# A change to a kernel

A Trainium2 kernel in Tile. Each change is traced through the code before it is run; then its result is given, and at the end why.

## The inputs

From the reference program:

~~~python
D_MODEL = 2048
BATCH = 1
SEQ = 256
DEPTH = 2
GRID_W = 64
HEAD_DIM = 128
N_HEADS = 16
N_KV = 4
GROUP = N_HEADS // N_KV
Q_WIDTH = N_HEADS * HEAD_DIM
KV_WIDTH = N_KV * HEAD_DIM
AXIS_DIM = HEAD_DIM // 2
ROPE_THETA = 10000.0
Q_BLOCK = 128
N_FOURIER_GROUPS = 4
FOURIER_GROUP_DIM = 256
F_WIDTH = N_FOURIER_GROUPS * FOURIER_GROUP_DIM
IN_WIDTH = Q_WIDTH + 2 * KV_WIDTH + F_WIDTH
N_BRANCHES = 2
MEM_TOKENS = 256
X_HEADS = 4
X_HEAD_DIM = 128
X_WIDTH = X_HEADS * X_HEAD_DIM
D_FF = 5632
CONV_WIDTH = 3
EPS = 1e-6
kernel_name = "hybrid_gqa_fourier_memxattn_convffn_encoder"
_drawn_inputs = setup_inputs
def setup_inputs(seed: int = 0) -> dict:
    key = jax.random.key(seed)
    ks = jax.random.split(key, 24)
    L = DEPTH
    def dense(k, shape, fan_in):
        return jax.random.normal(k, shape, jnp.float32) * (fan_in ** -0.5)
    def gain(k, shape):
        return 1.0 + 0.02 * jax.random.normal(k, shape, jnp.float32)
    return {
        'x': jax.random.normal(ks[0], (BATCH, SEQ, D_MODEL), jnp.float32),
        'mem': jax.random.normal(ks[1], (BATCH, MEM_TOKENS, D_MODEL), jnp.float32),
        'mix_pre_g': gain(ks[2], (L, D_MODEL)),
        'w_in': dense(ks[3], (L, D_MODEL, IN_WIDTH), D_MODEL),
        'q_norm_g': gain(ks[4], (L, HEAD_DIM)),
        'k_norm_g': gain(ks[5], (L, HEAD_DIM)),
        'w_attn_o': dense(ks[6], (L, Q_WIDTH, D_MODEL), Q_WIDTH),
        'w_four_o': dense(ks[7], (L, F_WIDTH, D_MODEL), F_WIDTH),
        'w_gate': dense(ks[8], (L, D_MODEL, N_BRANCHES * D_MODEL), D_MODEL),
        'b_gate': 0.01 * jax.random.normal(ks[9], (L, N_BRANCHES * D_MODEL), jnp.float32),
        'w_mix_o': dense(ks[10], (L, D_MODEL, D_MODEL), D_MODEL),
        'mix_post_g': gain(ks[11], (L, D_MODEL)),
        'xa_pre_g': gain(ks[12], (L, D_MODEL)),
        'mem_norm_g': gain(ks[13], (L, D_MODEL)),
        'w_xq': dense(ks[14], (L, D_MODEL, X_WIDTH), D_MODEL),
        'w_xkv': dense(ks[15], (L, D_MODEL, 2 * X_WIDTH), D_MODEL),
        'w_xo': dense(ks[16], (L, X_WIDTH, D_MODEL), X_WIDTH),
        'xa_post_g': gain(ks[17], (L, D_MODEL)),
        'ffn_pre_g': gain(ks[18], (L, D_MODEL)),
        'w_up': dense(ks[19], (L, D_MODEL, 2 * D_FF), D_MODEL),
        'conv_w': dense(ks[20], (L, CONV_WIDTH, 2 * D_FF), CONV_WIDTH),
        'conv_b': 0.01 * jax.random.normal(ks[21], (L, 2 * D_FF), jnp.float32),
        'w_down': dense(ks[22], (L, D_FF, D_MODEL), D_FF),
        'ffn_post_g': gain(ks[23], (L, D_MODEL)),
    }
def setup_inputs(seed=0):
    import zlib
    import numpy as np
    out = dict(_drawn_inputs(seed))
    spreads = {}
    factors = {'q_norm_g': 8.0,
     'k_norm_g': 8.0,
     'b_gate': 8.0,
     'mix_post_g': 2.939,
     'xa_pre_g': 3.614,
     'xa_post_g': 3.38,
     'ffn_pre_g': 2.933,
     'conv_b': 6.088,
     'ffn_post_g': 4.243}
    for name, (base, spread) in spreads.items():
        noise = np.random.default_rng([zlib.crc32(name.encode()), seed]).standard_normal(out[name].shape)
        drawn = base * np.exp(spread * noise) if base else spread * noise
        out[name] = __import__('jax').numpy.asarray(drawn.astype(out[name].dtype))
    for name, factor in factors.items():
        out[name] = (out[name] * factor).astype(out[name].dtype)
    return out
~~~

## The kernel

This version passes the check below.

~~~python
from contextlib import ExitStack
import numpy as np
import concourse.bass as bass
import concourse.tile as tile
from concourse import mybir
from concourse._compat import with_exitstack
F32 = mybir.dt.float32
F32R = mybir.dt.float32r
AF = mybir.ActivationFunctionType
ALU = mybir.AluOpType
AX = mybir.AxisListType
PSUM = bass.MemoryType.PSUM
P = 128
D = 2048
T = 256
L = 2
KT = D // P
NH = 16
NKV = 4
GRP = NH // NKV
DFF = 5632
NQ = 4
QK = DFF // P // NQ
EPS = 1e-6
UW = 2048
HW = 1024
O_MIXPRE, O_MIXPOST, O_XAPRE, O_MEMG, O_XAPOST, O_FFNPRE, O_FFNPOST = range(0, 112, 16)
O_BG, O_CW0, O_CW1, O_CW2, O_CB, O_QG, O_KG, NPAR = 112, 144, 232, 320, 408, 496, 497, 498
C_ID, C_COS, C_SIN, NCON = 0, 128, 384, 640
C_T1, C_CC, C_SC, NDFT = 0, 512, 1024, 1536
@with_exitstack
def encoder(ctx: ExitStack, tc: tile.TileContext, t, out):
    nc = tc.nc
    def pool(name, bufs=1, **kw):
        return ctx.enter_context(tc.tile_pool(name=name, bufs=bufs, **kw))
    cp = pool("const")
    big = pool("big")
    wp = pool("weights", 2)
    t1 = pool("tmp1", 5)
    t2 = pool("tmp2", 5)
    sm = pool("small", 4)
    ps_mm = pool("ps_mm", 4, space=PSUM)
    ps_sc = pool("ps_sc", 2, space=PSUM)
    ps_pt = pool("ps_pt", 1, space=PSUM)
    ps_pv = pool("ps_pv", 1, space=PSUM)
    ones = cp.tile([P, P], F32, tag="ones", name="ones")
    nc.vector.memset(ones, 1.0)
    eps_t = cp.tile([P, 1], F32, tag="eps", name="eps_t")
    nc.vector.memset(eps_t, EPS)
    zero_t = cp.tile([P, 2], F32, tag="zero", name="zero_t")
    nc.vector.memset(zero_t, 0.0)
    con = cp.tile([P, NCON], F32, tag="con", name="con")
    ident = con[:, C_ID : C_ID + P]
    cos_t = con[:, C_COS : C_COS + T]
    sin_t = con[:, C_SIN : C_SIN + T]
    pars = [cp.tile([P, NPAR], F32, tag=f"par{l}", name=f"par{l}") for l in range(L)]
    X = big.tile([P, KT, T], F32, tag="X", name="X")
    def load_x(k, n):
        nc.sync.dma_start(X[:, k : k + n], t["x"][:, k * T : (k + n) * T].rearrange("p (k n) -> p k n", k=n))
    def tmp1(name, dt=F32):
        return t1.tile([P, T], dt, tag="t1", name=name)
    def tmp2(name, dt=F32):
        return t2.tile([P, 2, T], dt, tag="t2", name=name)
    def psum(name):
        return ps_mm.tile([P, 512], F32, tag="mm", name=name)
    def psum_pv(name):
        return ps_pv.tile([P, 512], F32, tag="pv", name=name)
    def psum_pt(name):
        return ps_pt.tile([P, 512], F32, tag="pt", name=name)
    def load(src, n=UW, loads=1):
        w = wp.tile([P, UW], F32, tag="w32", name="w32")
        m = n // loads
        for c in range(0, n, m):
            nc.sync.dma_start(w[:, c : c + m], src[:, c : c + m])
        return w
    class Unit:
        def __init__(self, src, n=UW, w=None):
            self.n = n
            self.w = load(src, n) if w is None else w
            self.parts = []
        def split(self, pieces=None):
            for c in range(HW * len(self.parts), self.n, HW):
                if pieces == 0:
                    break
                pieces = pieces and pieces - 1
                m = min(HW, self.n - c)
                hi = wp.tile([P, HW], F32R, tag="whi", name="whi", bufs=4)
                nc.scalar.copy(hi[:, :m], self.w[:, c : c + m])
                lo = wp.tile([P, HW], F32R, tag="wlo", name="wlo", bufs=4)
                nc.vector.tensor_sub(lo[:, :m], self.w[:, c : c + m], hi[:, :m].bitcast(F32))
                self.parts.append((hi, lo))
        def __call__(self, col, width=P):
            hi, lo = self.parts[col // HW]
            c = col % HW
            return hi[:, c : c + width], lo[:, c : c + width]
    def unit(src, n=UW):
        w = Unit(src, n)
        w.split()
        return w
    def block(ps, w, col, a, first, last):
        hi, lo = w(col)
        nc.tensor.matmul(ps, hi, a, start=first, stop=False, skip_group_check=True)
        nc.tensor.matmul(ps[:, :T], lo, a[:, 0:T], start=False, stop=last, skip_group_check=True)
    def block_merged(ps, w, col, a, first, last):
        hi, lo = w(col)
        for i, (x, y) in enumerate(((hi, a[:, :T]), (hi, a[:, T:]), (lo, a[:, :T]))):
            nc.tensor.matmul(ps[:, :T], x, y, start=first and i == 0, stop=last and i == 2)
    def flat(a, kt):
        return a[:, kt].rearrange("p s n -> p (s n)")
    def ws_chunk(src, A, nkt, name="ws", blk=block, between=None):
        w = unit(src, nkt * P)
        ps = psum(name)
        for k in range(nkt):
            blk(ps, w, k * P, flat(A, k), k == 0, k == nkt - 1)
            if k == 8 and between is not None:
                between()
        return ps
    def ko_ws(src, A, dst):
        w = Unit(src[0])
        w.split(1)
        yield
        w.split()
        yield
        pss = [psum(f"ko{j}") for j in range(4)]
        for g in range(4):
            ahead = unit(src[g + 1]) if g < 3 else None
            yield
            for k in range(4):
                kt = 4 * g + k
                for j in range(4):
                    block_merged(pss[j], w, k * 512 + j * P, flat(A, kt), kt == 0, kt == KT - 1)
            w = ahead
            if g == 3:
                for j in range(4):
                    nc.scalar.copy(dst[j], pss[j][:, :T])
            yield
    def ko_as(src, A, pss, w0=None):
        w = Unit(src[0], w=w0)
        w.split(1)
        yield
        w.split()
        yield
        pss += [psum(f"as{j}") for j in range(2)]
        for g in range(4):
            ahead = unit(src[g + 1]) if g < 3 else None
            yield
            for k in range(4):
                kt = 4 * g + k
                hi, lo = w(k * 512, 512)
                for j in range(2):
                    ah = A[:, kt, 0, j * P : (j + 1) * P]
                    al = A[:, kt, 1, j * P : (j + 1) * P]
                    nc.tensor.matmul(pss[j], ah, hi, start=kt == 0, stop=False)
                    nc.tensor.matmul(pss[j], ah, lo, start=False, stop=False)
                    nc.tensor.matmul(pss[j], al, hi, start=False, stop=kt == KT - 1)
            w = ahead
            yield
    def run(gen):
        for _ in gen:
            pass
    def merge(ps, dst):
        b = tmp1("half")
        nc.scalar.copy(b, ps[:, T : 2 * T])
        nc.vector.tensor_add(dst, ps[:, :T], b)
    def split(src, dst):
        nc.scalar.copy(dst[:, 0], src)
        nc.vector.tensor_sub(dst[:, 1], src, dst[:, 0].bitcast(F32))
    def scaled_split(src, gain, dst):
        nc.scalar.activation(dst[:, 0], src, AF.Copy, scale=gain)
        return nc.vector.scalar_tensor_tensor(
            out=dst[:, 1], in0=src, scalar=gain, in1=dst[:, 0].bitcast(F32), op0=ALU.mult, op1=ALU.subtract
        )
    class Sums:
        def __init__(self, name, ps, ahead):
            self.acc = sm.tile([P, 2, T], F32, tag="acc", name=name, bufs=2)
            self.ps = ps
            self.ahead = ahead
            self.n = self.seen = 0
            self.waiting = []
        def add(self, src):
            pair = len(src.shape) == 3
            if self.n < 2 and not (self.n and pair):
                sq = self.acc if pair else self.acc[:, self.n]
            else:
                sq = tmp2("sq") if pair else tmp1("sq1")
            nc.scalar.activation(sq, src, AF.Square)
            if 1 < self.n < self.ahead:
                acc = self.acc if pair else self.acc[:, self.n % 2]
                nc.gpsimd.tensor_add(acc, acc, sq)
            self.n += 2 if pair else 1
            if self.n == self.ahead:
                nc.gpsimd.tensor_add(self.acc[:, 0], self.acc[:, 0], self.acc[:, 1])
                self.waiting.append((self.acc[:, 0], self.n))
            elif self.n > self.ahead:
                self.waiting += [(sq[:, 0], 1), (sq[:, 1], 1)] if pair else [(sq, 1)]
        def flush(self):
            if self.seen == 0 and self.waiting:
                nc.tensor.matmul(self.ps[:, 0:2], ones, zero_t, start=True, stop=False, skip_group_check=True)
            for a, n in self.waiting:
                self.seen += n
                for j in range(2):
                    nc.tensor.matmul(
                        self.ps[:, j : j + 1],
                        a[:, j * P : (j + 1) * P],
                        ones[:, 0:1],
                        start=False,
                        stop=self.seen == KT,
                        skip_group_check=True,
                    )
            self.waiting = []
    def rstd(ps):
        s = sm.tile([P, 2], F32, tag="std_t", name="std_t")
        root = nc.scalar.activation(s, ps[:, 0:2], AF.Sqrt, scale=1.0 / D, bias=eps_t)
        r = sm.tile([P, 2], F32, tag="rstd_t", name="rstd_t")
        nc.vector.reciprocal(r, s)
        return r, root
    def spread(r, ps):
        n = r.shape[1]
        for j in range(n):
            dg = sm.tile([P, P], F32, tag="dg", name="dg", bufs=2)
            i = nc.vector.tensor_scalar_mul(dg, ident, r[:, j : j + 1])
            nc.tensor.matmul(ps[:, j * P : (j + 1) * P], ones, dg, start=True, stop=True, skip_group_check=True)
        return i
    def rsqrt(v, name):
        shape = list(v.shape)
        r = sm.tile(shape, F32, tag=f"{name}_r", name="r", bufs=1)
        nc.scalar.activation(r, v, AF.Sqrt)
        nc.vector.reciprocal(r, r)
        a = sm.tile(shape, F32, tag=f"{name}_a", name="a", bufs=1)
        nc.vector.scalar_tensor_tensor(out=a, in0=v, scalar=-0.5, in1=r, op0=ALU.mult, op1=ALU.mult)
        nc.vector.tensor_mul(a, a, r)
        nc.vector.scalar_tensor_tensor(out=r, in0=a, scalar=1.5, in1=r, op0=ALU.add, op1=ALU.mult)
        return r
    def sqrt_ahead(src):
        j = sm.tile([P, 1], F32, tag="junk", name="junk")
        nc.scalar.activation(j, src, AF.Sqrt)
    class Pre:
        def __init__(self, sums):
            self.sums = sums
        def tokens(self, eps=False):
            self.sums.flush()
            self.t, _ = rstd(self.sums.ps)
            if eps:
                self.et = sm.tile([P, 2], F32, tag="et", name="et", bufs=2)
                nc.vector.tensor_scalar(
                    self.et, self.sums.ps[:, 0:2], EPS / D, EPS * EPS, op0=ALU.mult, op1=ALU.add
                )
        def everywhere(self):
            ps = self.sums.ps
            spread(self.t, ps[:, T:])
            self.b = sm.tile([P, T], F32, tag="rb", name="rb", bufs=1)
            nc.scalar.copy(self.b, ps[:, T:])
    def post_pre(y, ysum, gains, A, feed, fill=None):
        if fill is not None:
            next(fill)
        if feed is not None:
            next(feed)
        ysum.flush()
        ps = ysum.ps
        rt, root = rstd(ps)
        diag = spread(rt, ps[:, T:])
        if fill is not None:
            next(fill)
        if A is not None:
            sums = Sums("acc_pre", psum_pt("ps_pre"), KT)
        R = ps[:, T:]
        for k in range(0, KT, 2):
            for i in range(2 if k == 0 and A is not None else 1):
                kk = slice(i, i + 1) if k == 0 and A is not None else slice(k, k + 2)
                m = kk.stop - kk.start
                d = tmp2("dx")
                nc.vector.tensor_mul(d[:, :m], y[:, kk], R[:, None, :].to_broadcast([P, m, T]))
                on_pool = k > 0 if A is not None else k % 8 != 2 and k != 14
                (nc.gpsimd if on_pool else nc.vector).tensor_add(X[:, kk], X[:, kk], d[:, :m])
                if k == 0 and i == 0:
                    R = tmp1("rb_post")
                    nc.scalar.copy(R, ps[:, T:])
                if A is not None:
                    for c in range(kk.start, kk.stop):
                        lo = scaled_split(X[:, c], gains[c], A[:, c])
                        if c == 0 or c % 4 == 1 or c % 4 == 3:
                            with tc.issue_after(lo.ins):
                                next(feed)
            if A is not None:
                if k >= 4:
                    sums.add(X[:, k - 4 : k - 2])
                if k == 6 and fill is not None:
                    run(fill)
            else:
                nc.sync.dma_start(out[:, k * T : (k + 2) * T].rearrange("p (k n) -> p k n", k=2), X[:, k : k + 2])
        if A is not None:
            for k in (KT - 4, KT - 2):
                sums.add(X[:, k : k + 2])
        return None if A is None else Pre(sums)
    def att_scores(q, k, qs):
        sc = ps_sc.tile([P, 2, T], F32, tag="sc", name="sc")
        for j in range(2):
            nc.tensor.matmul(sc[:, j], q[:, j * P : (j + 1) * P], k, start=True, stop=True)
        mx = sm.tile([P, 2], F32, tag="mx", name="mx")
        nc.vector.tensor_reduce(mx, sc, axis=AX.X, op=ALU.max)
        nb = sm.tile([P, 2], F32, tag="nb", name="nb")
        nc.vector.scalar_tensor_tensor(out=nb, in0=mx, scalar=-1.0, in1=qs, op0=ALU.mult, op1=ALU.mult)
        e = tmp2("e")
        su = sm.tile([P, 2], F32, tag="su", name="su")
        for j in range(2):
            nc.scalar.activation(
                e[:, j], sc[:, j], AF.Exp, scale=qs[:, j : j + 1], bias=nb[:, j : j + 1], accum_out=su[:, j : j + 1]
            )
        ri = sm.tile([P, 2], F32, tag="ri", name="ri")
        nc.vector.reciprocal(ri, su)
        for j in range(2):
            nc.vector.tensor_scalar_mul(e[:, j], e[:, j], ri[:, j : j + 1])
        return e
    def att_out(h, e, v, o):
        pt = psum_pt("pt").rearrange("p (k n) -> p k n", k=2)
        for kt in range(2):
            for j in range(2):
                nc.tensor.transpose(pt[:, kt, j * P : (j + 1) * P], e[:, j, kt * P : (kt + 1) * P], ident)
        et = tmp2("et")
        nc.scalar.copy(et, pt)
        pv = psum_pv("pv")
        for kt in range(2):
            nc.tensor.matmul(pv[:, :T], v(kt), et[:, kt], start=kt == 0, stop=kt == 1)
        nc.scalar.copy(o[:, h, 0], pv[:, :T])
        nc.vector.tensor_sub(o[:, h, 1], pv[:, :T], o[:, h, 0].bitcast(F32))
    def gains_of(p_, g0):
        return [p_[:, g0 + k : g0 + k + 1] for k in range(KT)]
    def operand(name):
        return big.tile([P, KT, 2, T], F32R, tag="A", name=name)
    sqrt_ahead(eps_t)
    par = pars[0]
    nc.sync.dma_start(par[:, :O_MIXPOST], t["par"][0][:, :O_MIXPOST])
    load_x(0, 2)
    w0 = load(t["w_vu"][0, 0, 0], loads=2)
    load_x(2, 2)
    nc.sync.dma_start(par[:, O_MIXPOST:], t["par"][0][:, O_MIXPOST:])
    A = operand("A_mix")
    pss_v = []
    feed = ko_as(t["w_vu"][0, 0], A, pss_v, w0)
    gains = gains_of(par, O_MIXPRE)
    sums = Sums("acc_x", psum_pt("ps_pre"), KT)
    for k in range(KT):
        if k % 4 == 0 and k < 12:
            load_x(k + 4, 4)
        scaled_split(X[:, k], gains[k], A[:, k])
        if k == 1:
            next(feed)
            next(feed)
        if k % 2:
            sums.add(X[:, k - 1 : k + 1])
            next(feed)
    nc.sync.dma_start(con, t["con"])
    pre = Pre(sums)
    for l in range(1, L):
        nc.sync.dma_start(pars[l], t["par"][l])
    rm_b = rm_t = None
    for l in range(L):
        qkvu = big.tile([P, 32, T], F32, tag="C", name="qkvu")
        q_r, k_r = qkvu[:, 0:16], qkvu[:, 16:20]
        v_s = qkvu[:, 20:24].rearrange("p (k a) n -> p k (a n)", k=2)
        u_s = qkvu[:, 24:32].rearrange("p (k a) n -> p k (a n)", k=2)
        hb = sm.tile([P, 2 * KT], F32, tag="hb", name="hb", bufs=1)
        nc.vector.tensor_scalar_mul(hb, par[:, O_BG : O_BG + 2 * KT], 0.5)
        def token_major(pss, dst):
            for j in range(2):
                nc.scalar.activation(dst(j), pss[j], AF.Copy, scale=pre.t[:, j : j + 1])
        pss = []
        feed = ko_as(t["w_vu"][l, 1], A, pss)
        for _ in range(4):
            next(feed)
        pre.tokens(True)
        token_major(pss_v, lambda j: v_s[:, j])
        run(feed)
        token_major(pss, lambda j: u_s[:, j, 0:512])
        pss = []
        run(ko_as(t["w_vu"][l, 2], A, pss))
        pre.everywhere()
        token_major(pss, lambda j: u_s[:, j, 512:1024])
        def rope(raw, g, dst):
            x2 = tmp2("x2")
            for a, b in ((0, 32), (32, 0), (64, 96), (96, 64)):
                nc.scalar.activation(x2[a : a + 32], raw[b : b + 32], AF.Copy, scale=par[b : b + 32, g : g + 1])
            nc.vector.scalar_tensor_tensor(
                out=dst, in0=raw, scalar=par[:, g : g + 1], in1=cos_t[:, None, :].to_broadcast([P, 2, T]),
                op0=ALU.mult, op1=ALU.mult,
            )
            nc.vector.tensor_mul(x2, x2, sin_t[:, None, :].to_broadcast([P, 2, T]))
            nc.vector.tensor_add(dst, dst, x2)
        def heads(w, i, n, g, dst):
            raw = tmp2("raw")
            for j in range(2):
                merge(ws_chunk(w[j], A, KT, name="qk"), raw[:, j])
                if j == 0:
                    yield
            sq = tmp2("hsq")
            nc.scalar.activation(sq, raw, AF.Square)
            rope(raw, g, dst)
            yield
            ps = psum_pv("ps_h")
            for a in range(2):
                for j in range(2):
                    nc.tensor.matmul(
                        ps[:, 2 * a + j : 2 * a + j + 1],
                        sq[:, a, j * P : (j + 1) * P],
                        ones[:, 0:1],
                        start=True,
                        stop=True,
                    )
            nc.vector.scalar_tensor_tensor(
                out=n[:, i : i + 2],
                in0=ps[:, 0:4].rearrange("p (a j) -> p a j", a=2),
                scalar=1.0 / P,
                in1=pre.et[:, None, :].to_broadcast([P, 2, 2]),
                op0=ALU.mult,
                op1=ALU.add,
            )
        kn = sm.tile([P, NKV, 2], F32, tag="kn", name="kn", bufs=1)
        qs = sm.tile([P, NH, 2], F32, tag="qs", name="qs", bufs=1)
        pairs = [(j, kn, O_KG, k_r, 0) for j in range(0, NKV, 2)] + [(j, qs, O_QG, q_r, NKV) for j in range(0, NH, 2)]
        before = None
        for j, n, g, dst, w0 in pairs:
            this = heads([t["w_qk"][l, w0 + j + i] for i in range(2)], j, n, g, dst[:, j : j + 2])
            next(this)
            if before is not None:
                run(before)
            next(this)
            before = this
            if n is qs and j == 0:
                kn = rsqrt(kn, "kn")
            if n is qs and j in (2, 4):
                i = j - 2
                ps = psum_pt("ps_kn")
                spread(kn[:, i : i + 2].rearrange("p a j -> p (a j)"), ps)
                kk = k_r[:, i : i + 2]
                nc.vector.tensor_mul(kk, kk, ps.rearrange("p (a n) -> p a n", a=2))
        dft = wp.tile([P, UW], F32, tag="w32", name="dft")
        nc.sync.dma_start(dft[:, :NDFT], t["dft"])
        dft_s = dft[:, C_T1 : C_T1 + 2 * T].rearrange("p (k n) -> p k n", k=2)
        dft_c = dft[:, C_CC : C_CC + 2 * T].rearrange("p (k n) -> p k n", k=2)
        dft_n = dft[:, C_SC : C_SC + 2 * T].rearrange("p (k n) -> p k n", k=2)
        F = big.tile([P, 8, 2, T], F32R, tag="F", name="F")
        def tokens(g):
            ab = tmp2("ab")
            ps = psum("dft1")
            for c in range(2):
                for k in range(2):
                    nc.tensor.matmul(
                        ps[:, c * T : (c + 1) * T],
                        u_s[:, k, (2 * g + c) * P : (2 * g + c + 1) * P],
                        dft_s[:, k],
                        start=k == 0,
                        stop=k == 1,
                    )
            nc.scalar.copy(ab.rearrange("p a n -> p (a n)"), ps)
            return ab
        def channels(g, ab):
            for m in range(2):
                ps = psum("dft2")
                for lo, hi, tab2 in ((0, 129, dft_c), (129, 256, dft_n)):
                    for k in range(2):
                        nc.tensor.matmul(
                            ps[:, lo:hi],
                            tab2[:, k, m * P : (m + 1) * P],
                            ab[:, k, lo:hi],
                            start=k == 0,
                            stop=k == 1,
                        )
                even = tmp1("even")
                nc.scalar.copy(even[:, :129], ps[:, :129])
                f = tmp1("f")
                nc.vector.tensor_sub(f[:, 1:128], even[:, 1:128], ps[:, 129:256])
                nc.vector.tensor_add(f[:, 255:128:-1], even[:, 1:128], ps[:, 129:256])
                nc.vector.tensor_copy(f[:, 0:129:128], even[:, 0:129:128])
                split(f, F[:, 2 * g + m])
        ab = [tokens(0)]
        run(before)
        for g in range(1, 4):
            ab.append(tokens(g))
            channels(g - 1, ab[g - 1])
        qs = rsqrt(qs, "qs")
        nc.vector.tensor_scalar_mul(qs, qs, float(P) ** -0.5)
        channels(3, ab[3])
        O = big.tile([P, NH, 2, T], F32R, tag="B", name="O")
        e = [None] * (NH + 1)
        for h in range(NH + 1):
            if h < NH:
                e[h] = att_scores(q_r[:, h], k_r[:, h // GRP], qs[:, h])
            if h:
                j = (h - 1) // GRP
                att_out(h - 1, e[h - 1], lambda kt, j=j: v_s[:, kt, j * P : (j + 1) * P], O)
        M = big.tile([P, KT, 2, T], F32R, tag="C", name="M")
        fw = None
        for c in range(KT):
            gate = []
            for b in range(2):
                g = tmp1("gate")
                merge(ws_chunk(t["w_g"][l, 2 * c + b], A, KT, name="g"), g)
                nc.vector.tensor_mul(g, g, pre.b)
                gate.append(g)
                nc.scalar.activation(g, g, AF.Tanh, scale=0.5, bias=hb[:, b * KT + c : b * KT + c + 1])
            if c % 2 == 0:
                fw = unit(t["w_fo"][l, c // 2])
            ps = psum("f")
            for k in range(8):
                block(ps, fw, (c % 2) * 1024 + k * P, flat(F, k), k == 0, k == 7)
            f = tmp1("fo")
            merge(ps, f)
            nc.vector.scalar_tensor_tensor(out=gate[1], in0=gate[1], scalar=1.0, in1=f, op0=ALU.add, op1=ALU.mult)
            a = tmp1("ao")
            merge(ws_chunk(t["w_ao"][l, c], O, KT, name="a"), a)
            nc.vector.scalar_tensor_tensor(out=gate[0], in0=gate[0], scalar=1.0, in1=a, op0=ALU.add, op1=ALU.mult)
            nc.vector.tensor_add(gate[0], gate[0], gate[1])
            scaled_split(gate[0], 0.5, M[:, c])
        def projected(src, A_in, nkt, per, g_post, between=None):
            y = big.tile([P, KT, T], F32, tag="F", name="y")
            ysum = Sums("acc_y", psum_pv("ps_post"), KT - 4 if per > 1 else KT - 2)
            gains = gains_of(par, g_post)
            raw = None
            for c0 in range(0, KT, per):
                w = unit(src[c0 // per], per * nkt * P)
                for i in range(per):
                    c = c0 + i
                    ps = psum("y")
                    whole = per > 1 or c == KT - 1
                    for k in range(nkt):
                        (block_merged if whole else block)(
                            ps, w, (i * nkt + k) * P, flat(A_in, k), k == 0, k == nkt - 1
                        )
                        if c == KT - 1 and k == 8:
                            ysum.flush()
                    if whole:
                        ysum.add(ps[:, :T])
                        nc.vector.tensor_scalar_mul(y[:, c], ps[:, :T], gains[c])
                    else:
                        if raw is None:
                            raw = tmp2("yraw")
                        r = raw[:, c % 2]
                        merge(ps, r)
                        nc.scalar.activation(y[:, c], r, AF.Copy, scale=gains[c])
                        if c == KT - 2:
                            ysum.add(r)
                        elif c % 2:
                            ysum.add(raw)
                            raw = None
                    if c == 1:
                        sqrt_ahead(ysum.acc[:, 0, 0:1])
                    if between is not None:
                        between(c)
            return y, ysum
        MA = big.tile([P, KT, 2, T], F32R, tag="B", name="MA")
        msum = Sums("acc_m", psum_pt("ps_m"), KT) if l == 0 else None
        held = []
        def memory(c, MA, p_, msum=None):
            if c % 2 == 0:
                m = tmp2("m")
                nc.sync.dma_start(m, t["mem"][:, c * T : (c + 2) * T].rearrange("p (k n) -> p k n", k=2))
                held[:] = [m]
                if msum is not None:
                    msum.add(m)
            scaled_split(held[0][:, c % 2], p_[:, O_MEMG + c : O_MEMG + c + 1], MA[:, c])
        y, ysum = projected(t["w_mo"][l], M, KT, 1, O_MIXPOST, lambda c: memory(c, MA, par, msum))
        if l == 0:
            ps = msum.ps
            msum.flush()
            r, _ = rstd(ps)
            rm_t = cp.tile([P, 2], F32, tag="rm_t", name="rm_t")
            nc.vector.tensor_copy(rm_t, r)
            spread(rm_t, ps[:, T:])
            rm_b = cp.tile([P, T], F32, tag="rm_b", name="rm_b")
            nc.scalar.copy(rm_b, ps[:, T:])
        xb = big.tile([P, 16, T], F32, tag="C", name="xb")
        qx, kx = xb[:, 0:4], xb[:, 4:8]
        vx = xb[:, 8:12].rearrange("p (k a) n -> p k (a n)", k=2)
        def memory_key(src, MA, dst):
            w = unit(src)
            yield
            ps = psum_pt("kx")
            for k in range(KT):
                block(ps, w, k * P, flat(MA, k), k == 0, k == KT - 1)
            yield
            merge(ps, dst)
            nc.vector.tensor_mul(dst, dst, rm_b)
        A = operand("A_xa")
        feed = ko_ws(t["w_xq"][l], A, [qx[:, j] for j in range(4)])
        pre = post_pre(y, ysum, gains_of(par, O_XAPRE), A, feed, memory_key(t["w_xk"][l, 1 if l else 0], MA, kx[:, 1 if l else 0]))
        for j in range(2 if l else 1, 4):
            run(memory_key(t["w_xk"][l, j], MA, kx[:, j]))
        if l:
            nc.scalar.copy(kx[:, 0], kx_next)
        pre.tokens()
        qsx = sm.tile([P, 2], F32, tag="qsx", name="qsx")
        nc.vector.tensor_scalar_mul(qsx, pre.t, float(P) ** -0.5)
        ex = [att_scores(qx[:, h], kx[:, h], qsx) for h in range(4)]
        pss = []
        run(ko_as(t["w_xv"][l], MA, pss))
        for j in range(2):
            nc.scalar.activation(vx[:, j], pss[j], AF.Copy, scale=rm_t[:, j : j + 1])
        OX = big.tile([P, 4, 2, T], F32R, tag="A", name="OX")
        for h in range(4):
            att_out(h, ex[h], lambda kt, h=h: vx[:, kt, h * P : (h + 1) * P], OX)
        y, ysum = projected(t["w_xo"][l], OX, 4, 4, O_XAPOST)
        A = operand("A_ff")
        first = [tmp2("up0"), tmp2("up1")]
        first = [first[j // 2][:, j % 2] for j in range(4)]
        feed = ko_ws(t["w_up_ko"][l], A, first)
        pre = post_pre(y, ysum, gains_of(par, O_FFNPRE), A, feed)
        def conv(u, c, name):
            nc.vector.tensor_mul(u, u, pre.b)
            r = tmp1(name)
            nc.scalar.activation(
                r, u, AF.Identity, scale=par[:, O_CW1 + c : O_CW1 + c + 1], bias=par[:, O_CB + c : O_CB + c + 1]
            )
            nc.vector.scalar_tensor_tensor(
                out=r[:, 1:T], in0=u[:, 0 : T - 1], scalar=par[:, O_CW0 + c : O_CW0 + c + 1], in1=r[:, 1:T],
                op0=ALU.mult, op1=ALU.add,
            )
            nc.vector.scalar_tensor_tensor(
                out=r[:, 0 : T - 1], in0=u[:, 1:T], scalar=par[:, O_CW2 + c : O_CW2 + c + 1], in1=r[:, 0 : T - 1],
                op0=ALU.mult, op1=ALU.add,
            )
            return r
        NC = DFF // P
        G = [None] * NQ
        def up(c):
            qt, i = divmod(c, QK)
            if i == 0:
                G[qt] = big.tile([P, QK, 2, T], F32R, tag="C" if qt % 2 == 0 else "B", name="G")
            r = []
            for b in range(2):
                if c < 2:
                    u = first[2 * c + b]
                else:
                    u = tmp1("u")
                    ps = third[b] if c == 2 else ws_chunk(t["w_up"][l, 2 * (c - 2) + b], A, KT, name="up")
                    merge(ps, u)
                r.append(conv(u, b * NC + c, "cv"))
            nc.scalar.activation(r[0], r[0], AF.Gelu_apprx_tanh)
            nc.vector.tensor_mul(r[0], r[0], r[1])
            split(r[0], G[qt][:, i])
        third = [ws_chunk(t["w_up"][l, 0], A, KT, name="up")]
        pre.tokens()
        third.append(ws_chunk(t["w_up"][l, 1], A, KT, name="up"))
        pre.everywhere()
        MA_next = None
        AHEAD = 1
        done = 0
        y = None
        for qt in range(NQ):
            until = min(NC, (qt + 1) * QK + (AHEAD if qt + 1 < NQ else 0))
            for c in range(done, until):
                up(c)
            done = until
            if qt == 0:
                y = big.tile([P, KT, T], F32, tag="F", name="yf")
            if qt == NQ - 1:
                ysum = Sums("acc_f", psum_pv("ps_post"), KT - 2)
                gains = gains_of(par, O_FFNPOST)
            for c in range(KT):
                last = qt == NQ - 1 and c == KT - 1
                ps = ws_chunk(
                    t["w_dn"][l, qt, c], G[qt], QK, "dn", block_merged if last else block, ysum.flush if last else None
                )
                if qt == 0:
                    merge(ps, y[:, c])
                elif last:
                    nc.vector.tensor_add(y[:, c], y[:, c], ps[:, :T])
                else:
                    nc.vector.tensor_add(y[:, c], y[:, c], ps[:, :T])
                    nc.vector.tensor_add(y[:, c], y[:, c], ps[:, T:])
                if qt == NQ - 1:
                    if l + 1 < L:
                        if c == 0:
                            MA_next = big.tile([P, KT, 2, T], F32R, tag="C", name="MA_next")
                        memory(c, MA_next, pars[l + 1])
                    if c == 3:
                        sqrt_ahead(ysum.acc[:, 0, 0:1])
                    if c >= KT - 2:
                        ysum.add(y[:, c])
                        nc.scalar.activation(y[:, c], y[:, c], AF.Copy, scale=gains[c])
                    elif c % 2:
                        ysum.add(y[:, c - 1 : c + 1])
                        for i in (c - 1, c):
                            nc.scalar.activation(y[:, i], y[:, i], AF.Copy, scale=gains[i])
        if l + 1 < L:
            A = operand("A_mix")
            pss_v = []
            feed = ko_as(t["w_vu"][l + 1, 0], A, pss_v)
            kx_next = cp.tile([P, T], F32, tag="kx_next", name="kx_next")
            fill = memory_key(t["w_xk"][l + 1, 0], MA_next, kx_next)
            pre = post_pre(y, ysum, gains_of(pars[l + 1], O_MIXPRE), A, feed, fill)
            par = pars[l + 1]
        else:
            post_pre(y, ysum, None, None, None)
def _units(w, order, k0, nk):
    k, n = w.shape
    v = w.reshape(k // P, P, n // P, P)[k0 : k0 + nk]
    v = v.transpose(2, 1, 0, 3)
    if order is not None:
        v = v[order]
    return np.ascontiguousarray(v).reshape(v.shape[0], P, nk * P)
def _packed(w, nk, per):
    u = _units(w, None, 0, nk)
    return np.ascontiguousarray(u.reshape(-1, per, P, nk * P).transpose(0, 2, 1, 3)).reshape(-1, P, per * nk * P)
def _outer(w):
    k, n = w.shape
    v = w.reshape(4, 4, P, n // 512, 512).transpose(3, 0, 2, 1, 4)
    return np.ascontiguousarray(v).reshape(n // 512, 4, P, 2048)
def _cols(v):
    return np.ascontiguousarray(v.reshape(-1, P).T)
def _fm(x):
    return np.ascontiguousarray(x.T.reshape(KT, P, T).transpose(1, 0, 2)).reshape(P, KT * T)
def _constants():
    c = np.zeros((P, NCON), np.float32)
    d = np.zeros((P, NDFT), np.float32)
    c[:, C_ID : C_ID + P] = np.eye(P, dtype=np.float32)
    inv = (1.0 / (np.float32(10000.0) ** (np.arange(0, 64, 2, dtype=np.float32) / np.float32(64)))).astype(np.float32)
    tok = np.arange(T)
    pos = np.stack([tok // 64, tok % 64]).astype(np.float32)
    for half in range(2):
        ang = (inv[:, None] * pos[half][None, :]).astype(np.float32).astype(np.float64)
        for part in range(2):
            p0 = half * 64 + part * 32
            c[p0 : p0 + 32, C_COS : C_COS + T] = np.cos(ang)
            c[p0 : p0 + 32, C_SIN : C_SIN + T] = np.sin(ang) * (-1.0 if part == 0 else 1.0)
    n = np.arange(T)
    ang = 2.0 * np.pi * ((n[:, None] * n[None, :]) % T) / T
    s = np.concatenate([np.cos(ang)[:, :129], np.sin(ang)[:, 1:128]], axis=1)
    for col, m in ((C_T1, s), (C_CC, np.cos(ang) / T), (C_SC, np.sin(ang) / T)):
        d[:, col : col + 2 * T] = m.reshape(2, P, T).transpose(1, 0, 2).reshape(P, 2 * T)
    return c, d
def _layout(i):
    NC = DFF // P
    a = {"x": _fm(i["x"][0]), "mem": _fm(i["mem"][0])}
    a["con"], a["dft"] = _constants()
    par = np.zeros((L, P, NPAR), np.float32)
    st = {k: [] for k in ("w_vu", "w_qk", "w_g", "w_fo", "w_ao", "w_mo", "w_xk", "w_xv", "w_xq", "w_xo", "w_up_ko", "w_up", "w_dn")}
    pairs = [b * NC + c for c in range(NC) for b in range(2)]
    for l in range(L):
        for o, n in (
            (O_MIXPRE, "mix_pre_g"), (O_MIXPOST, "mix_post_g"), (O_XAPRE, "xa_pre_g"), (O_MEMG, "mem_norm_g"),
            (O_XAPOST, "xa_post_g"), (O_FFNPRE, "ffn_pre_g"), (O_FFNPOST, "ffn_post_g"), (O_BG, "b_gate"),
            (O_CB, "conv_b"), (O_QG, "q_norm_g"), (O_KG, "k_norm_g"),
        ):
            v = _cols(i[n][l])
            par[l, :, o : o + v.shape[1]] = v
        for j, o in enumerate((O_CW0, O_CW1, O_CW2)):
            par[l, :, o : o + 2 * NC] = _cols(i["conv_w"][l, j])
        w = i["w_in"][l]
        st["w_vu"].append(_outer(w[:, 2560:]))
        st["w_qk"].append(_units(w[:, :2560], list(range(16, 20)) + list(range(16)), 0, KT))
        st["w_g"].append(_units(i["w_gate"][l], [b * KT + c for c in range(KT) for b in range(2)], 0, KT))
        st["w_fo"].append(_packed(i["w_four_o"][l], 8, 2))
        st["w_ao"].append(_units(i["w_attn_o"][l], None, 0, KT))
        st["w_mo"].append(_units(i["w_mix_o"][l], None, 0, KT))
        st["w_xk"].append(_units(i["w_xkv"][l][:, :512], None, 0, KT))
        st["w_xv"].append(_outer(i["w_xkv"][l][:, 512:])[0])
        st["w_xq"].append(_outer(i["w_xq"][l])[0])
        st["w_xo"].append(_packed(i["w_xo"][l], 4, 4))
        w = i["w_up"][l]
        first = np.concatenate([w[:, c * P : (c + 1) * P] for c in pairs[:4]], axis=1)
        st["w_up_ko"].append(_outer(first)[0])
        st["w_up"].append(_units(w, pairs[4:], 0, KT))
        st["w_dn"].append(np.stack([_units(i["w_down"][l], None, q * QK, QK) for q in range(NQ)]))
    a["par"] = par
    for k, v in st.items():
        a[k] = np.stack(v)
    return a
def kernel(**inputs):
    import concourse.bacc as bacc
    from concourse.bass_utils import run_bass_kernel_spmd
    arrays = _layout({k: np.asarray(v) for k, v in inputs.items()})
    nc = bacc.Bacc("TRN2", target_bir_lowering=False, num_devices=1)
    t = {
        k: nc.dram_tensor(f"in_{k}", v.shape, mybir.dt.from_np(v.dtype), kind="ExternalInput").ap()
        for k, v in arrays.items()
    }
    out = nc.dram_tensor("out", (P, KT * T), F32, kind="ExternalOutput").ap()
    with tile.TileContext(nc) as tc:
        encoder(tc, t, out)
    r = run_bass_kernel_spmd(nc, [{f"in_{k}": v for k, v in arrays.items()}], core_ids=[0])
    got = r.results[0]["out"]
    return np.ascontiguousarray(got.reshape(P, KT, T).transpose(1, 0, 2).reshape(D, T).T).reshape(1, T, D)
~~~

## The check

Each version is built for the chip and then run in the instruction-level simulator with its race detector on. The run must end, and the outputs must be finite and agree with the reference within bounds. A version can fail by a data race, a semaphore race, a deadlock, NaN or inf, wrong values, a read of memory that it has not written, or a refusal by the build. The simulator fills memory that was never written with NaN and refuses most reads of bytes that still belong to an earlier tile. Tile gives a tile its slot at its first write; tiles of one tag take their slots in the order in which the code first writes them, while other ready work may be reordered; a deadlock over slots is found when the kernel is built.

## Change 1, to the kernel above

~~~diff
--- before.py
+++ after.py
@@ -36,7 +36,7 @@
     cp = pool("const")
     big = pool("big")
     wp = pool("weights", 2)
-    t1 = pool("tmp1", 5)
+    t1 = pool("tmp1", 3)
     t2 = pool("tmp2", 5)
     sm = pool("small", 4)
     ps_mm = pool("ps_mm", 4, space=PSUM)
@@ -67,27 +67,22 @@
         return ps_pv.tile([P, 512], F32, tag="pv", name=name)
     def psum_pt(name):
         return ps_pt.tile([P, 512], F32, tag="pt", name=name)
-    def load(src, n=UW, loads=1):
-        w = wp.tile([P, UW], F32, tag="w32", name="w32")
-        m = n // loads
-        for c in range(0, n, m):
-            nc.sync.dma_start(w[:, c : c + m], src[:, c : c + m])
+    def load(src, n=HW):
+        w = wp.tile([P, HW], F32, tag="w32", name="w32", bufs=5)
+        nc.sync.dma_start(w[:, :n], src)
         return w
     class Unit:
-        def __init__(self, src, n=UW, w=None):
-            self.n = n
-            self.w = load(src, n) if w is None else w
+        def __init__(self, src, n=UW):
+            self.cuts = [(c, min(HW, n - c)) for c in range(0, n, HW)]
+            self.loaded = [load(src[:, c : c + m], m) for c, m in self.cuts]
             self.parts = []
-        def split(self, pieces=None):
-            for c in range(HW * len(self.parts), self.n, HW):
-                if pieces == 0:
-                    break
-                pieces = pieces and pieces - 1
-                m = min(HW, self.n - c)
+        def split(self, pieces=2):
+            i = len(self.parts)
+            for (_, m), w in list(zip(self.cuts, self.loaded))[i : i + pieces]:
                 hi = wp.tile([P, HW], F32R, tag="whi", name="whi", bufs=4)
-                nc.scalar.copy(hi[:, :m], self.w[:, c : c + m])
+                nc.scalar.copy(hi[:, :m], w[:, :m])
                 lo = wp.tile([P, HW], F32R, tag="wlo", name="wlo", bufs=4)
-                nc.vector.tensor_sub(lo[:, :m], self.w[:, c : c + m], hi[:, :m].bitcast(F32))
+                nc.vector.tensor_sub(lo[:, :m], w[:, :m], hi[:, :m].bitcast(F32))
                 self.parts.append((hi, lo))
         def __call__(self, col, width=P):
             hi, lo = self.parts[col // HW]
@@ -135,7 +130,7 @@
                     nc.scalar.copy(dst[j], pss[j][:, :T])
             yield
     def ko_as(src, A, pss, w0=None):
-        w = Unit(src[0], w=w0)
+        w = w0 or Unit(src[0])
         w.split(1)
         yield
         w.split()
@@ -172,7 +167,7 @@
         )
     class Sums:
         def __init__(self, name, ps, ahead):
-            self.acc = sm.tile([P, 2, T], F32, tag="acc", name=name, bufs=2)
+            self.acc = sm.tile([P, 2, T], F32, tag="acc", name=name, bufs=1)
             self.ps = ps
             self.ahead = ahead
             self.n = self.seen = 0
@@ -331,7 +326,7 @@
     par = pars[0]
     nc.sync.dma_start(par[:, :O_MIXPOST], t["par"][0][:, :O_MIXPOST])
     load_x(0, 2)
-    w0 = load(t["w_vu"][0, 0, 0], loads=2)
+    w0 = Unit(t["w_vu"][0, 0, 0])
     load_x(2, 2)
     nc.sync.dma_start(par[:, O_MIXPOST:], t["par"][0][:, O_MIXPOST:])
     A = operand("A_mix")
@@ -433,11 +428,10 @@
                 spread(kn[:, i : i + 2].rearrange("p a j -> p (a j)"), ps)
                 kk = k_r[:, i : i + 2]
                 nc.vector.tensor_mul(kk, kk, ps.rearrange("p (a n) -> p a n", a=2))
-        dft = wp.tile([P, UW], F32, tag="w32", name="dft")
-        nc.sync.dma_start(dft[:, :NDFT], t["dft"])
-        dft_s = dft[:, C_T1 : C_T1 + 2 * T].rearrange("p (k n) -> p k n", k=2)
-        dft_c = dft[:, C_CC : C_CC + 2 * T].rearrange("p (k n) -> p k n", k=2)
-        dft_n = dft[:, C_SC : C_SC + 2 * T].rearrange("p (k n) -> p k n", k=2)
+        dft_s, dft_t = load(t["dft"][:, C_T1:C_CC], 2 * T), load(t["dft"][:, C_CC:NDFT], 4 * T)
+        dft_s = dft_s[:, : 2 * T].rearrange("p (k n) -> p k n", k=2)
+        dft_c = dft_t[:, : 2 * T].rearrange("p (k n) -> p k n", k=2)
+        dft_n = dft_t[:, 2 * T :].rearrange("p (k n) -> p k n", k=2)
         F = big.tile([P, 8, 2, T], F32R, tag="F", name="F")
         def tokens(g):
             ab = tmp2("ab")
~~~

### Trace

1. The diff, hunk by hunk.
 - `t1 = pool("tmp1", 3)`: tag `t1` in SBUF goes from 5 slots of [128, 256] F32 (1 KiB per partition each) to 3.
 - `load`: tag `w32` goes from 2 slots of 2048 columns to 5 slots of 1024 columns, with one DMA per tile.
 - `Unit`: holds `cuts` and a list `loaded`; `split` walks both lists from `len(self.parts)`.
 - `ko_as`: `w0` is now a `Unit`, not a tile.
 - `Sums.acc`: tag `acc` goes from 2 slots of 2 KiB to 1.
 - The first `w0` becomes `Unit(t["w_vu"][0, 0, 0])`.
 - `dft`: one tile of 1536 used columns becomes two `w32` tiles, of 512 and 1024 used columns.

2. Space per partition. `w32` goes from 2*8192 = 16384 to 5*4096 = 20480 bytes, up 4096. `t1` drops 2*1024 = 2048. `acc` drops 2048. The net is 4096 - 2048 - 2048 = 0, so SBUF use does not grow.

3. The new `Unit`. For n = 2048 the cuts are (0, 1024) and (1024, 1024). For the down projection n = 11*128 = 1408, giving (0, 1024) and (1024, 384). `split(1)` takes [0:1], and the following `split()` has i = 1 and takes [1:3], which is the one remaining piece. A bare `split()` takes both. `__call__` still uses `col // HW`, and the parts are 1024 wide as before. Each `w[:, :m]` read is covered by the DMA `w[:, :n]` with n = m. For `_outer` weights, `w(k * 512, 512)` with k = 0..3 lands in parts 0, 0, 1, 1, never across a boundary. Indices close.

4. `w = w0 or Unit(src[0])`: `Unit` defines neither `__bool__` nor `__len__`, so an instance is true. `w_vu[0, 0, 0]` is the same block as `src[0]` with `src = t["w_vu"][0, 0]`. The later loop variable `w0` in the `pairs` loop does not touch the generator's own parameter. This closes.

5. `dft`. `C_T1:C_CC` is 0:512, loaded into 512 columns. `C_CC:NDFT` is 512:1536, loaded into 1024 columns. `dft_c` is columns 0:512 of `dft_t`, and `dft_n` is `dft_t[:, 512:]`, 512 columns wide. The reshapes to k=2, n=256 fit. Every byte read is loaded. Two of five `w32` slots stay held until `channels(3, ab[3])`, but no instruction before that needs more than a later unit's own two loads, so three free slots suffice.

6. Can 3 slots of tag `t1` serve the gate loop over `c in range(KT)`? The tiles in order of first write follow from `merge`, where `nc.scalar.copy(b, ps[:, T : 2 * T])` writes `half` before `nc.vector.tensor_add(dst, ps[:, :T], b)` writes `dst`.
 - b = 0: `half`, then g0. After the add, `half` is finished. Live: g0.
 - b = 1: `half`, then g1. During the add, g0, `half` and g1 are live, which is 3. Afterwards g0 and g1 are live.
 - `f = tmp1("fo"); merge(ps, f)`: `half` takes the third slot. The add then reads `half` and first-writes `f`.

 At that add g0, g1, `half` and `f` must all hold slots, which makes four.

7. Could one of the three be freed earlier? g0 is read by `nc.vector.scalar_tensor_tensor(out=gate[0], in0=gate[0], ...)` after `a`, and by `scaled_split(gate[0], 0.5, M[:, c])`. g1 is next read by the `scalar_tensor_tensor` that takes `f` as `in1`, and by `nc.vector.tensor_add(gate[0], gate[0], gate[1])`. The last reader of `half` is the very add that needs the slot for `f`. Thus the add waits for a release that depends on the add itself (`half`), or on instructions that depend on `f` (g1), or on `a`, whose tile is written after `f` under the same tag (g0). No reordering helps, since tiles of a tag are first written in code order. This is a cycle already at c = 0 of layer 0. The old count of 5 covered the four needed.

8. Other `t1` users. In `up(c)` for c >= 2: `half` and u, then r0; then r0, `half`, u is 3; then r0, u, r1 is 3. That fits. For c < 2 u is a `t2` tile, so only r0 and r1 count. `channels` holds `even` and `f`, which is 2. In `post_pre`, `rb_post` lives across the loop; `ko_ws` uses no `t1`, and `memory_key`'s merge adds one `half`, so 2. The gate loop is the place that needs four.

9. Can one `acc` slot serve? For layer 0, `msum` is made beside `ysum`. In `projected(t["w_mo"][l], ...)`, c = 0 makes no `ysum.add`, since `elif c % 2` is false. `between(0)` runs `memory`, where `msum.add(m)` squares straight into `acc_m` (self.n = 0). At c = 1 `ysum.add(raw)` squares into `acc_y`, which needs the same slot. `acc_m` is released only after `msum.flush()`, written after the whole `projected` call.

10. Could the scheduler finish `msum` first by reordering? The `msum` chain does not read `acc_y`, but its tiles share tag `t2` (5 slots), ordered with those of `ysum`. The first `yraw` stays held, because its square needs `acc_y`. At c = 3, 5, 7 and 9 each `ysum.add(raw)` first-writes a `sq` tile, whose reader is `nc.gpsimd.tensor_add(acc, acc, sq)` on `acc_y`, so each is held. One `yraw` plus four `sq` tiles fill all five slots, while `m` tiles for c = 10, 12 and 14 are still to come, and `msum.n` reaches `ahead` = KT only at c = 14. The slot for `acc_y` never frees. This is a second cycle, independent of the first.

11. Other `acc` pairs. `acc_x` is read out in `pre.tokens(True)` before the next accumulator is written. In `post_pre`, `ysum.flush()` precedes the first `sums.add` at k = 4. Those pairs are sequential and fit in one slot.

12. Weighing. Weight indexing, the `dft` split and the space sum all close. Two slot cycles stand, and both are certain on every schedule: the gate loop needs four `t1` tiles and has three (met first in code order), and `acc_m` with `acc_y` need two `acc` slots and have one. The forecast is a deadlock over slots, found when the kernel is built, with the first stuck instruction being the add in `merge(ps, f)` at c = 0.

Verdict before the run: it deadlocks (chance of passing: 2 in 100).

### Result

The version deadlocked.

~~~text
DeadlockException: Deadlock detected!
Tile hb_15258 (needed by I-15259, InstTensorScalarPtr from kernel.py::358) is waiting for a slot of tag 'hb' (without tag= or offset=, a tile's tag is its name) of pool 'small' (bufs=1); all of that tag's slots are held by hb_311.
Tile fo_2505 (needed by I-2508, InstTensorTensor from kernel.py::159) is waiting for a slot of tag 't1' of pool 'tmp1' (bufs=3); all of that tag's slots are held by gate_2374, gate_2425, half_2506.
Tile f_2665 (needed by I-2666, InstMatmult from kernel.py::97) is waiting for a slot of tag 'mm' of pool 'ps_mm' (bufs=4); all of that tag's slots are held by a_2523, f_2488, g_2576, g_2627.
Tile whi_2749 (needed by I-2750, InstTensorCopy from kernel.py::83) is waiting for a slot of tag 'whi' (without tag= or offset=, a tile's tag is its name) of pool 'weights' (bufs=4); all of that tag's slots are held by whi_2484, whi_2692, whi_2696, whi_2745.
Tile w32_2877 (needed by I-2878, InstDMACopy from kernel.py::72) is waiting for a slot of tag 'w32' (without tag= or offset=, a tile's tag is its name) of pool 'weights' (bufs=5); all of that tag's slots are held by w32_2743, w32_2792, w32_2794, w32_2842, w32_2844.
If the tiles on a line above must be live at the same time, raise bufs= for their tag or give some of them another tag.
  line 772, in kernel: with tile.TileContext(nc) as tc:
~~~

## Trying a fix

Steps 6 and 7 found the first fault: `fo_2505` waits for tag `t1` (bufs=3), held by `gate_2374`, `gate_2425` and `half_2506`, so four slots are needed. Steps 9 and 10 found the second, `acc_m` against `acc_y`, which the message does not reach. Both must be mended within the same space.

~~~diff
--- before.py
+++ after.py
@@ -37,5 +37,5 @@
     big = pool("big")
     wp = pool("weights", 2)
-    t1 = pool("tmp1", 3)
+    t1 = pool("tmp1", 4)
     t2 = pool("tmp2", 5)
     sm = pool("small", 4)
@@ -168,5 +168,8 @@
     class Sums:
         def __init__(self, name, ps, ahead):
-            self.acc = sm.tile([P, 2, T], F32, tag="acc", name=name, bufs=1)
+            if name == "acc_m":
+                self.acc = big.tile([P, 2, T], F32, tag="A", name=name)
+            else:
+                self.acc = sm.tile([P, 2, T], F32, tag="acc", name=name, bufs=1)
             self.ps = ps
             self.ahead = ahead
@@ -244,5 +247,5 @@
             ps = self.sums.ps
             spread(self.t, ps[:, T:])
-            self.b = sm.tile([P, T], F32, tag="rb", name="rb", bufs=1)
+            self.b = sm.tile([P, T], F32, tag="acc", name="rb", bufs=1)
             nc.scalar.copy(self.b, ps[:, T:])
     def post_pre(y, ysum, gains, A, feed, fill=None):
~~~

Four `t1` slots hold both gates, `half` and `fo`. `acc_m` takes tag `A`, idle between the gate loop and `A_xa`, so `acc_y` has its slot. `rb` shares `acc`: its last reads precede the next accumulator, and the previous one is flushed before `everywhere`. Its 1024 bytes pay for the fourth `t1` slot, while `w32` keeps five. The risk is an overlooked overlap on a shared slot; every order traced is sequential, so a pass is likely. Chance of passing: 87 in 100.

The patched version passed the check.

The run confirms that the three hunks together pass; none was tested alone, and the patched version was not run on a chip. The patch cures both slot faults and keeps the half-size loads and five `w32` slots. It gives up one of the two `t1` slots cut. `acc_m` now waits for the last reads of `A_mix`, and `acc_y` for those of `pre.b`. The code shows no other place to mend.

## Why change 1 failed

The rule comes from the check as stated: a tile takes its slot at its first write, in code order within a tag. A slot cannot free if its release depends on the write that waits for it. The waits on the other tags likely queue behind that of `t1`. Before the change, five `t1` slots protected the gate loop, and two `acc` slots protected the accumulators filled side by side.

On a chip. The build stops while the instructions are being ordered, so no program exists and nothing reaches a chip.

The trace in hindsight. Step 10 finds a real cycle but counts it wrongly. It leaves out the `yraw` and `m` tiles that are live beside the `sq` tiles. At c = 6 the first `yraw`, the `sq` tiles of c = 3 and 5, the `yraw` of c = 6 and its `m` already fill the five `t2` slots. The `sq` tile of `msum.add(m)` then finds none, before the `sq` tiles of c = 7 and 9 are reached. Step 5 is loose on one point: `dft_s` is last read in `tokens(3)`, so only `dft_t` stays held until `channels(3, ab[3])`. Steps 6 and 7 decided it.

Step 8 is incomplete, since it leaves out the `sq1` tiles. In the `w_xo` projection `KT - 4` is 12 and `nkt` is 4, so `k == 8` is never reached. The four `sq1` tiles of c = 12 to 15 are kept for the flush, which follows them in code order. The flush reads them one by one, so no cycle is shown with three slots, though that is not run. The four slots of the patched version hold all four.

The second fault, in steps 9 and 10, is not named by the message and is not run by itself. The patched version keeps one `acc` slot but places `acc_m` under tag `A`, so it does not have that fault.

To carry over. When a change lowers the slot count of a tag, count at each first write the tiles whose release depends on that write or on a later first write under the tag, including a helper's temporary that the writing instruction still reads, as `half` is in `merge`. For a tag cut to one slot, check whether any two of its tiles must be live at once, such as two accumulators filled in the same loop.
